# A change to a kernel

A Trainium2 kernel in raw Bass. Each change is traced through the code before it is run; then its result is given, and at the end why.

## The inputs

From the reference program:

~~~python
D_MODEL = 1024
BATCH = 1
SEQ = 256
DEPTH = 1
HEAD_DIM = 64
ROPE_DIM = HEAD_DIM // 4
ROPE_THETA = 500000.0
DIFF_HEADS = 4
DIFF_V_DIM = 2 * HEAD_DIM
NSA_HEADS = 8
NSA_KV_HEADS = 2
NSA_GROUP = NSA_HEADS // NSA_KV_HEADS
N_BRANCH = 3
CMP_BLOCK = 32
CMP_STRIDE = 16
CMP_HIDDEN = 4 * HEAD_DIM
SEL_BLOCK = 64
SEL_TOP_N = 16
WINDOW = 512
D_FF = 2816
Q_BLOCK = 128
SEL_Q_CHUNK = 64
MIX_WIDTH = DIFF_HEADS * DIFF_V_DIM + NSA_HEADS * HEAD_DIM
IN_SIZES = (DIFF_HEADS * 2 * HEAD_DIM, DIFF_HEADS * 2 * HEAD_DIM, DIFF_HEADS * DIFF_V_DIM,
            NSA_HEADS * HEAD_DIM) + (NSA_KV_HEADS * HEAD_DIM,) * 6 + (NSA_HEADS * N_BRANCH,)
IN_WIDTH = sum(IN_SIZES)
EPS = 1e-6
NEG_INF = -1e30
FORCE_SCORE = 1e9
DEPTH_2 = 2
ATTN_HEADS = 16
ATTN_KV_HEADS = 4
ATTN_GROUP = ATTN_HEADS // ATTN_KV_HEADS
ATTN_HEAD_DIM = 64
ATTN_Q_DIM = ATTN_HEADS * ATTN_HEAD_DIM
ATTN_KV_DIM = ATTN_KV_HEADS * ATTN_HEAD_DIM
ATTN_IN_DIM = ATTN_Q_DIM + 2 * ATTN_KV_DIM
WINDOW_2 = 128
def setup_inputs(seed=0):
    out = dict(first_inputs(seed))
    for name, value in second_inputs(seed + 1).items():
        if name != "x":
            out[name + "_2"] = value
    return out
def setup_inputs(seed=0):
    import zlib
    import numpy as np
    out = dict(_drawn_inputs(seed))
    spreads = {}
    factors = {'lambda_k1': 8.0,
     'lambda_q2': 8.0,
     'cmp_pe_k': 8.0,
     'attn_q_gain_2': 7.648,
     'attn_k_gain_2': 8.0,
     'gdn_norm_2': 3.486,
     'ffn_conv_b_2': 5.572,
     'attn_sinks_2': 8.0}
    for name, (base, spread) in spreads.items():
        noise = np.random.default_rng([zlib.crc32(name.encode()), seed]).standard_normal(out[name].shape)
        drawn = base * np.exp(spread * noise) if base else spread * noise
        out[name] = jnp.asarray(drawn.astype(out[name].dtype))
    for name, factor in factors.items():
        out[name] = (out[name] * factor).astype(out[name].dtype)
    return out
~~~

## The kernel

This version passes the check below. Parts that the changes do not touch are left out, as marked.

~~~python
from contextlib import ExitStack
import numpy as _np
import concourse.bass as bass
from concourse import mybir
SEQ, D = 256, 1024
ITEM = 2048
EPS = 1e-6
NEG = -1e30
MIX_Q_ORDER = [0, 4, 1, 5, 2, 6, 3, 7]
ATT_Q_ORDER = [8 * p + 4 * a + j for p in range(2) for j in range(4) for a in range(2)]
ATT_HEADS = [4 * g + h for g in range(4) for h in (0, 2, 1, 3)]
LEVELS = [32, 64]
PARAMS = {"gains": 56, "subln": 1, "gdn_norm": 1, "gdn_conv": 128, "ffn_conv": 144, "ffn_bias": 48, "a_log": 16,
          "dt_bias": 16, "pe": 32, "w2k": 256, "w2v": 128, "lambdas": 256, "qk_gain": 128, "sinks": 16, "small": 448}
CONSTS = {"ident": 128, "causal": 128, "before": 128, "upto": 128, "after": 128, "blocks": 128,
          "neg_eye": 32, "not_below": 32, "cmp_valid": 32, "own_head": 8, "spread": 128, "rope": 32, "inv_freq": 8,
          "ones": 128}
COUNTS = [("ff1", 33), ("mix_in", 15), ("mix_out", 4), ("ff2", 33), ("att_in", 6), ("att_out", 4),
          ("glu1", 36), ("gdn_qkv", 16), ("gdn_z", 8), ("gdn_out", 8), ("glu2", 36)]
FIRST, N_ITEMS = {}, 0
for _name, _n in COUNTS:
# ... lines 22 to 31 stand in the diff
Z_GATE_AT = [6, 9, 13, 20, 25]
Z_SPLIT_AT = [7, 11, 14, 22, 30]
MIX_ORDER = [9, 0, 1, 2, 3, 11, 12, 13, 14, 4, 5, 6, 7, 8, 10]
TURN_AT = [3, 4, 5, 6, 10, 11, 12]
def two_blocks(nc, ins, out):
# ... lines 37 to 39 left out
    with ctx:
# ... lines 41 to 45 left out
        w_hi = sb("w_hi", [128, 3, ITEM], f32r)
# ... lines 47 to 56 left out
        xn = sb("xn", [128, 2, D])
        post_gain = sb("post_gain", [128, D])
        par = sb("par", [128, sum(PARAMS.values())])
        con = sb("con", [128, sum(CONSTS.values())])
# ... lines 61 to 64 left out
        def columns(buffer, table, name):
            at = 0
# ... lines 67 to 80 left out
        ident = C("ident")
        gains = P("gains").rearrange("p (n k) -> p n k", k=8)
        bank = [ctx.enter_context(nc.psum_tensor(f"bank{i}", [128, 512], f32)) for i in range(8)]
        used = [0]
        def room(*shape):
# ... lines 86 to 88 left out
            at = used[0]
# ... lines 90 to 147 left out
        at = [0]
# ... lines 149 to 157 left out
        sumsq = small(4)
        rstd = small(2)
# ... lines 160 to 191 left out
        par_loaded, con_loaded = sem("par_loaded"), sem("con_loaded")
        post_gain_loaded, stored = sem("post_gain_loaded"), sem("stored")
        w_hi_done, w_lo_done, item_done = sem("w_hi_done"), sem("w_lo_done"), sem("item_done")
        dve_step, act_step, pool_step = sem("dve_step"), sem("act_step"), sem("pool_step")
        x_ready = sem("x_ready")
        squares_ready, variance_ready, rstd_ready = sem("squares_ready"), sem("variance_ready"), sem("rstd_ready")
        rows_ready, turned, turned_hi, turned_lo = sem("rows_ready"), sem("turned"), sem("turned_hi"), sem("turned_lo")
        gate_scaled, gate_conv, gate_tanh = sem("gate_scaled"), sem("gate_conv"), sem("gate_tanh")
        hid_ready, hid_hi, hid_lo = sem("hid_ready"), sem("hid_hi"), sem("hid_lo")
        y_done = sem("y_done")
        y_scaled, gate_rows = sem("y_scaled"), sem("gate_rows")
        half_turned, half_hi, half_lo = sem("half_turned"), sem("half_hi"), sem("half_lo")
# ... lines 204 to 234 left out
        d_last, d_solved, r_read_scaled = sem("d_last"), sem("d_solved"), sem("r_read_scaled")
        r_keys, r_new, r_new_copied = sem("r_keys"), sem("r_new"), sem("r_new_copied")
        r_state, r_state_copied, r_read, r_rhs = sem("r_state"), sem("r_state_copied"), sem("r_read"), sem("r_rhs")
        r_out, r_out_read = sem("r_out"), sem("r_out_read")
# ... lines 239 to 242 left out
        HEADS = {"mix_in": [], "att_in": []}
# ... lines 244 to 281 left out
        def turn(name):
            return 4 * TURNS.index(name)
        def halves(name, t, k=0):
            return 8 * HALVED.index(name) + 4 * t + k // 2
        def half_bank(t, k):
            return bank[((0, 1, 6, 7), (2, 3, 0, 1))[t][k // 2]][:, 128 * (k % 2):128 * (k % 2) + 128]
        block = ctx.enter_context(nc.Block())
        def ffn_order(engine, name, tile, down):
            pairs, i0 = FFNS[name][0] // 2, FIRST[name]
            def pair(m, q):
                i = i0 + 2 + 3 * (m - 1)
                tile(2 * m, i, q)
                tile(2 * m + 1, i + 1, q)
                down(m - 1, i + 2, q)
            tile(0, i0, 0)
            tile(1, i0 + 1, 0)
            pair(1, 0)
            looped = (pairs - 2) // 2 - (name == "glu2")
            with engine.Fori(0, looped) as q:
                pair(2, q)
                pair(3, q)
            for m in range(2 + 2 * looped, pairs):
                pair(m, 0)
            down(pairs - 1, i0 + 3 * pairs - 1, 0)
        @block.sync
        def _(sp):
            sp.dma_start(x[:, 0, :], ins["x"][0:128, :]).then_inc(x_loaded[0], 16)
            sp.dma_start(x[:, 1, :], ins["x"][128:256, :]).then_inc(x_loaded[1], 16)
            sp.dma_start(con[:, 0:128], ins["consts"][:, 0:128]).then_inc(con_loaded, 16)
            sp.dma_start(par[:, :], ins["params"]).then_inc(par_loaded, 16)
            sp.dma_start(pos_i[:, :], ins["positions"]).then_inc(par_loaded, 16)
            for s in range(3):
                sp.dma_start(raw[:, s, :], ins["weights"][s]).then_inc(slot_loaded[s], 16)
            sp.wait_ge(con_loaded, 16)
            sp.dma_start(con[:, 128:], ins["consts"][:, 128:]).then_inc(con_loaded, 16)
            with sp.Fori(1, N_ITEMS // 3) as r:
                for s in range(3):
                    sp.wait_ge(w_lo_done, 3 * r + s - 2)
                    item = ins["weights"][bass.ds(3 * r + s, 1), :, :]
                    sp.dma_start(raw[:, s, :], item.rearrange("a p n -> p (a n)")).then_inc(slot_loaded[s], 16)
            for i in range(N_ITEMS // 3 * 3, N_ITEMS):
                sp.wait_ge(w_lo_done, i - 2)
                sp.dma_start(raw[:, i % 3, :], ins["weights"][i]).then_inc(slot_loaded[i % 3], 16)
            for t in range(2):
                sp.wait_ge(x_ready, 2 * len(NORMS) + t - 1)
# ... lines 327 to 329 left out
        def _(pe):
            def exact(to, w, left, start, stop, moving_w=False):
                w_parts, l_parts = w, left
                pairs = [(w_parts[0], l_parts[0]), (w_parts[0], l_parts[1]), (w_parts[1], l_parts[0])]
                for n, (a, b) in enumerate(pairs):
                    lhsT, rhs = (b, a) if moving_w else (a, b)
                    last = nc.tensor.matmul(to, lhsT, rhs, start=start and n == 0, stop=stop and n == 2)
                return last
            def weights(i, a, b):
                return w_hi[:, i % 3, a:b], w_lo[:, i % 3, a:b]
            def left(k, a=0, b=SEQ):
# ... lines 341 to 368 stand in the diff
                name, at = ("gdn_out0", j) if j < 4 else ("gdn_out1", j - 4)
                if j < 6:
                    pe.wait_ge(o_normed, j // 2 + 1)
                else:
                    pe.wait_ge(o_last, 1)
                if j in (4, 5):
                    pe.wait_ge(turned_lo, turn("gdn_out0") + j - 1)
                if j == 3:
                    pe.wait_ge(d_solved, 8)
                if j == 7:
                    pe.wait_ge(r_out_read, 7)
                for k in range(2):
                    for t in range(2):
                        rows = slice(2048 + 128 * (2 * j + k), 2176 + 128 * (2 * j + k))
                        last = nc.tensor.transpose(turned_bank(name, at)[:, 256 * k + 128 * t:256 * k + 128 * t + 128],
                                                   qkv[:, t, rows], ident)
# ... lines 385 to 392 stand in the diff
                    to = bank[4 + f % 4]
                    for part in range(2):
                        for k in range(8):
                            at = 1024 * part + 128 * k
                            if f == 0 and part == 0 and k % 2 == 0:
                                pe.wait_ge(turned_lo, turn(name) + k // 2 + 1)
                            last = exact(to[:, 256 * part:256 * part + 256], weights(i, at, at + 128), left(k),
                                         k == 0, k == 7)
                    last.then_inc(item_done, 1)
# ... lines 402 to 408 left out
                def down(m, i, q):
                    pe.wait_ge(w_lo_done, i + 1 + 6 * q)
                    pe.wait_ge(hid_lo, f0 + 2 * m + 2 + 4 * q)
                    final = m == n_tiles // 2 - 1
                    last = down_rows(m, i, 0)
                    if final:
                        last.then_inc(y_done, 1)
                    if name in BEHIND and m == n_tiles // 2 - 2:
                        return
                    if name in BEHIND and final:
# ... lines 419 to 427 stand in the diff
                                 kk == 0, kk == 7)
                last.then_inc(small_product, 1)
            def turn_small(n, use):
                pe.wait_ge(small_copied, use + 1)
                for t in range(2):
                    last = nc.tensor.transpose(bank[7][:, 32 * t:32 * t + n], small_T[0:n, 128 * t:128 * t + 128],
                                               ident[0:n, 0:n])
# ... lines 435 to 465 stand in the diff
                if b >= len(to):
                    pe.wait_ge(heads_copied, before + b + 1 - len(to))
                for j in range(2):
                    for t in range(2):
                        at = 128 * (2 * b + j)
                        last = nc.tensor.transpose(bank[to[b % len(to)]][:, 256 * j + 128 * t:256 * j + 128 * t + 128],
                                                   proj[:, t, at:at + 128], ident)
# ... lines 473 to 479 left out
            def project_block(i, n, count_before):
                pe.wait_ge(w_lo_done, i + 1)
# ... lines 482 to 484 left out
                last.then_inc(item_done, 1)
            def project_early(name, n, t):
                i = FIRST[name] + n
                pe.wait_ge(w_lo_done, i + 1)
                for kk in range(8):
                    if n == 0 and kk % 2 == 0:
                        pe.wait_ge(half_lo, halves(name, t, kk) + 1)
# ... lines 492 to 494 left out
                if t == 1:
                    last.then_inc(item_done, 1)
# ... lines 497 to 502 left out
            def attention(layer):
                groups, base, units, u_base = GROUPS[layer], GROUPS_BEFORE[layer], UNITS[layer], UNITS_BEFORE[layer]
                def scores(n):
# ... lines 506 to 512 left out
                    for c in range(count):
                        q, k, half_of, _, _, _ = HEADS[layer][h0 + c]
# ... lines 515 to 528 left out
                def values(u):
                    t, h0, count = groups[units[u]]
                    pe.wait_ge(expoT_ready, u_base + u + 1)
                    if layer == "mix_in" and h0 < 8:
                        for c in range(count):
                            _, _, _, v, _, head = HEADS[layer][h0 + c]
# ... lines 535 to 544 left out
                    for c in range(0, count, 2):
                        _, _, _, v, b, head = HEADS[layer][h0 + c]
# ... lines 547 to 559 left out
                for n in range(len(groups)):
# ... lines 561 to 568 left out
                    if layer == "mix_in" and n == 14:
                        for t in range(2):
                            pe.wait_ge(diff_normed, t + 1)
                        for j in range(2):
                            for k in (2 * j, 2 * j + 1):
                                for t in range(2):
                                    at = 256 * (k % 2) + 128 * t
# ... lines 576 to 579 left out
            def mixer_projection():
                first_rows("mix_in")
                for p, b in enumerate(MIX_ORDER):
# ... lines 583 to 587 left out
                    else:
                        kv, part = (b - 11) // 2, (b - 11) % 2
# ... lines 590 to 597 left out
                    if p == 1:
                        project_small(0, 24)
                        pe.wait_ge(c_twice, 1)
                        for kv in range(2):
                            for g in range(2):
                                for t in range(2):
                                    at = 512 * t + 256 * kv + 128 * g
# ... lines 605 to 614 left out
                    if p == 9:
                        pe.wait_ge(c_rows, 2)
                        for kv in range(2):
                            for h in range(2):
                                at = 512 + 256 * kv + 128 * h
# ... lines 620 to 677 left out
            def z_part(n):
                for c in range(z_chunks[0], z_chunks[0] + n):
                    i, t, kk = c // 16, c % 16 // 8, c % 8
                    if c % 16 == 0:
                        pe.wait_ge(w_lo_done, FIRST["gdn_z"] + i + 1)
# ... lines 683 to 689 left out
                    if c % 16 == 15:
                        last.then_inc(item_done, 1)
                z_chunks[0] += n
            def convolved():
                def rows(j):
# ... lines 695 to 703 left out
                def back(j):
# ... lines 705 to 707 left out
                    for n in range(2):
                        for t in range(2):
                            at = 128 * (2 * j + n)
# ... lines 711 to 714 left out
                def block_args():
                    pe.wait_ge(g_qk_copied, 8)
                    pe.wait_ge(a_masks, 1)
                    for t in range(2):
# ... lines 719 to 722 left out
                        nc.tensor.matmul(to[:, :], ident, spread(decay_sum[:, t, :], 32), start=False, stop=True)\
                            .then_inc(a_args, 1)
                def block_grams():
                    pe.wait_ge(g_conv_ready, 14)
                    for q in range(4):
                        for t in range(2):
                            for k in range(8):
                                at = 128 * t + 32 * q
                                rows_of = qkT[:, 8 + k, at:at + 32]
# ... lines 732 to 748 stand in the diff
                        turn_small(32, 1)
                    if k == 3:
                        pe.wait_ge(g_decay, 1)
# ... lines 752 to 934 left out
            pe.wait_ge(con_loaded, 16)
            ffn("ff1")
            pe.wait_ge(setup_done, 3)
            mixer_projection()
            attention("mix_in")
            project_out("mix_out")
            ffn("ff2")
            attention_projection()
# ... lines 943 to 949 stand in the diff
            for t in range(2):
                key_pairs(0, t)
            z_part(80)
# ... lines 953 to 956 left out
            project_out("gdn_out", 2)
            ffn("glu2")
        @block.scalar
        def _(act):
# ... lines 961 to 965 left out
            def split(i, r=0):
                if i >= N_ITEMS:
                    return
                act.wait_ge(slot_loaded[i % 3], 16 * (i // 3 + 1) + 16 * r)
                if i >= 3:
                    act.wait_ge(item_done, i - 2 + 3 * r)
                nc.scalar.activation(w_hi[:, i % 3, :], raw[:, i % 3, :], ACT.Copy).then_inc(w_hi_done, 1)
# ... lines 973 to 989 left out
            def norm_squares(name):
                n = NORMS.index(name)
                for t in range(2):
                    if n == 0:
                        act.wait_ge(x_loaded[t], 16)
                    else:
                        act.wait_ge(x_ready, 2 * n + t - 1)
                    nc.scalar.activation(xn[:, t, :], x[:, t, :], ACT.Square, accum_out=sumsq[:, t:t + 1])\
                        .then_inc(squares_ready, 1)
            def pre_norm(name):
                norm_squares(name)
                n = NORMS.index(name)
                if n == 0:
                    split(0)
                turn_out(name, lambda k: gains[:, n, k:k + 1])
                if n == 0:
                    split(1)
                split(FIRST[name] + 2)
                if n == 0:
# ... lines 1009 to 1015 stand in the diff
                    tanh_of = gate
                    if conv:
                        tap = P("ffn_conv")[:, 72 * (name == "glu2"):72 * (name == "glu2") + 72]
                        bias = P("ffn_bias")[:, 24 * (name == "glu2"):24 * (name == "glu2") + 24]
# ... lines 1020 to 1023 left out
                        act.wait_ge(gate_conv, f0 - 44 + f + 1 + 4 * q)
# ... lines 1025 to 1029 left out
                    act.wait_ge(hid_ready, f0 + f + 1 + 4 * q)
# ... lines 1031 to 1041 left out
            def results_done(name, t):
                if t == 0:
                    act.wait_ge(y_done, RESULTS.index(name) + 1)
                else:
                    act.wait_ge(item_done, FIRST[name] + dict(COUNTS)[name])
            def post_squares(name, both=(0, 1)):
                for y in range(2 * both[0], 2 * both[-1] + 2):
                    results_done(name, y // 2)
                    nc.scalar.activation(xn[:, y // 2, 512 * (y % 2):512 * (y % 2) + 512], bank[y][:, :], ACT.Square,
                                         accum_out=sumsq[:, y:y + 1]).then_inc(y_squares, 1)
            def turn_half(name, t):
                n = NORMS.index(name)
                for k in range(8):
                    if k % 2 == 0:
                        act.wait_ge(half_turned, halves(name, t, k) + 1)
                    last = nc.scalar.activation(aT_hi[:, k, 128 * t:128 * t + 128], half_bank(t, k), ACT.Copy,
                                                scale=gains[:, n, k:k + 1])
                    if k % 2:
                        last.then_inc(half_hi, 1)
            def row_squares(name, t):
                act.wait_ge(x_ready, 2 * NORMS.index(name) + t - 1)
                nc.scalar.activation(xn[:, t, :], x[:, t, :], ACT.Square, accum_out=sumsq[:, t:t + 1])\
                    .then_inc(squares_ready, 1)
            def into_halves(result, name):
                post_squares(result, (0,))
                split(FIRST[name] + 1)
                turn_half(name, 0)
                post_squares(result, (1,))
                split(FIRST[name] + 2)
# ... lines 1071 to 1076 stand in the diff
                for t in range(2):
                    last = nc.scalar.activation(proj[:, t, 256 * block:256 * block + 256],
                                                bank[4 + n % 3][:, 256 * t:256 * t + 256], ACT.Copy,
                                                scale=row_rstd[:, t:t + 1])
                last.then_inc(copied, 1)
            def copy_heads(layer, b, banks):
                scales, before = HEAD_BANKS[layer]
# ... lines 1084 to 1089 left out
                else:
                    at = 2 * b if b < 2 or layer == "att_in" else 2 * b - 4
# ... lines 1092 to 1098 left out
            def mixer_projection():
                for p, b in enumerate(MIX_ORDER):
# ... lines 1101 to 1104 left out
                    if p == 1:
                        for kv in range(2):
                            act.wait_ge(c_turned, kv + 1)
                            rows = bank[kv][:, :].rearrange("p (g c) -> p g c", g=2)
# ... lines 1109 to 1143 left out
            def splits(first, n):
                for i in range(first, first + n):
                    split(i + 3)
# ... lines 1147 to 1149 left out
            def attention(layer):
                groups, base, units, u_base = GROUPS[layer], GROUPS_BEFORE[layer], UNITS[layer], UNITS_BEFORE[layer]
                def exponentials(n):
# ... lines 1153 to 1157 left out
                    for c in range(count):
                        cols = slice(width * c, width * c + width)
# ... lines 1160 to 1241 left out
            def z_gate(i):
                act.wait_ge(item_done, FIRST["gdn_z"] + i + 1)
                nc.scalar.activation(z_silu[:, i, :], bank[3 + 4 * (i % 2)][:, :], ACT.Tanh, scale=0.5)\
                    .then_inc(z_tanh, 1)
            def out_squares(b, t):
                act.wait_ge(r_out_read, 2 * b + 2)
# ... lines 1248 to 1315 left out
            act.wait_ge(par_loaded, 32)
            ffn("ff1")
            into_halves("ff1", "mix_in")
# ... lines 1319 to 1334 stand in the diff
                split(FIRST["gdn_z"] + 3 + i)
                if i == 2:
                    decays_out(0, 0)
# ... lines 1338 to 1342 left out
            for b in range(3):
                delta(b)
            delta_last()
# ... lines 1346 to 1352 stand in the diff
            steps = [0]
            def link(instruction):
                steps[0] += 1
                instruction.then_inc(pool_step, 1)
                pool.wait_ge(pool_step, steps[0])
            def pad_values(heads_before, blocks_before, first):
# ... lines 1359 to 1366 left out
            def power(n, value, result):
                pool.wait_ge(variance_ready, n + 1)
                nc.gpsimd.tensor_tensor(result, value, half[:, 0:1].broadcast_to(result.shape), ALU.pow)\
                    .then_inc(rstd_ready, 1)
            def load_post_gain(n):
                if n:
                    pool.wait_ge(x_ready, 2 * n)
# ... lines 1374 to 1377 left out
            powers = [0]
            def power_of(value, result):
                power(powers[0], value, result)
                powers[0] += 1
            def pre_norm(to=rstd):
                for t in range(2):
                    power_of(rstd[:, t:t + 1], to[:, t:t + 1])
            def post_norm():
                pre_norm()
# ... lines 1387 to 1409 left out
            pool.wait_ge(rstd_ready, 2)
# ... lines 1411 to 1415 left out
            post_norm()
            pre_norm(row_rstd)
            load_post_gain(1)
# ... lines 1419 to 1426 stand in the diff
            norm_heads()
            pad_values(12, 17, 1280)
            pre_norm()
            pre_norm()
# ... lines 1431 to 1440 left out
            nc.gpsimd.tensor_copy(masks[:, 1, :].rearrange("p (h c) -> p h c", h=4), spread(C("after"), 4, 1))
# ... lines 1442 to 1473 left out
        def _(dve):
# ... lines 1475 to 1479 left out
            def split(i, r=0):
                if i >= N_ITEMS:
                    return
                dve.wait_ge(w_hi_done, i + 1 + 3 * r)
                nc.vector.tensor_tensor(w_lo[:, i % 3, :], raw[:, i % 3, :], w_hi[:, i % 3, :].bitcast(f32),
                                        ALU.subtract).then_inc(w_lo_done, 1)
            powers = [0]
            def power_of(instruction):
                powers[0] += 1
                instruction.then_inc(variance_ready, 1)
                dve.wait_ge(rstd_ready, powers[0])
            def turn_out(name, scale, banks=range(4)):
                n = TURNS.index(name)
                hi, lo = (hT_hi, hT_lo) if name == "gdn_out1" else (aT_hi, aT_lo)
                for j in banks:
# ... lines 1495 to 1503 left out
                    last.then_inc(turned_lo, 1)
            def pre_norm(name):
                n = NORMS.index(name)
                for t in range(2):
                    dve.wait_ge(squares_ready, 2 * n + t + 1)
                    power_of(nc.vector.tensor_scalar(rstd[:, t:t + 1], sumsq[:, t:t + 1], 1.0 / D, EPS,
                                                     ALU.mult, ALU.add))
                    nc.vector.tensor_scalar(xn[:, t, :], x[:, t, :], rstd[:, t:t + 1], None, ALU.mult)\
# ... lines 1512 to 1526 stand in the diff
                link(nc.vector.tensor_tensor(r, sumsq[:, 2 * t:2 * t + 1], sumsq[:, 2 * t + 1:2 * t + 2], ALU.add))
                powers[0] += 1
                nc.vector.tensor_scalar(r, r, 1.0 / D / factor ** 2, EPS / factor ** 2, ALU.mult, ALU.add)\
                    .then_inc(variance_ready, 1)
                for h in range(2):
# ... lines 1532 to 1544 stand in the diff
                    if k % 2 == 0:
                        dve.wait_ge(half_hi, halves(name, t, k) + 1)
                    rows = slice(128 * t, 128 * t + 128)
                    last = nc.vector.scalar_tensor_tensor(aT_lo[:, k, rows], half_bank(t, k), gains[:, n, k:k + 1],
                                                          aT_hi[:, k, rows].bitcast(f32), ALU.mult, ALU.subtract)
                    if k % 2:
                        last.then_inc(half_lo, 1)
            def into_halves(name, norm, factor):
# ... lines 1553 to 1559 left out
                for t in range(2):
                    dve.wait_ge(squares_ready, 2 * n + t + 1)
# ... lines 1562 to 1564 left out
            def plain_sum(name):
                for t in range(2):
                    if t == 0:
                        dve.wait_ge(y_done, RESULTS.index(name) + 1)
                    else:
                        dve.wait_ge(item_done, FIRST[name] + dict(COUNTS)[name])
                    nc.vector.tensor_tensor(x[:, t, 0:512], x[:, t, 0:512], bank[2 * t][:, :], ALU.add)
                    nc.vector.tensor_tensor(x[:, t, 512:1024], x[:, t, 512:1024], bank[2 * t + 1][:, :], ALU.add)\
                        .then_inc(x_ready, 1)
            def at_tile(table, f, q, tap):
# ... lines 1575 to 1581 stand in the diff
                    gate, up = bank[4 + f % 4][:, 0:256], bank[4 + f % 4][:, 256:512]
                    g = f_gate[:, f % 2, :]
                    if conv:
                        dve.wait_ge(gate_scaled, f0 - 44 + f + 1 + 4 * q)
                        nc.vector.scalar_tensor_tensor(g[:, 1:256], gate[:, 0:255], at_tile(tap, f, q, 1),
                                                       g[:, 1:256], ALU.mult, ALU.add).then_inc(conv_step, 1)
                        dve.wait_ge(conv_step, f0 - 44 + f + 1 + 4 * q)
# ... lines 1589 to 1591 left out
                    dve.wait_ge(gate_tanh, f0 + f + 1 + 4 * q)
                    nc.vector.scalar_tensor_tensor(f_tanh[:, f % 2, :], f_tanh[:, f % 2, :], 1.0, gate,
                                                   ALU.add, ALU.mult).then_inc(silu_step, 1)
                    dve.wait_ge(silu_step, f0 + f + 1 + 4 * q)
                    nc.vector.scalar_tensor_tensor(f_hid[:, f % 2, :], f_tanh[:, f % 2, :], 0.5, up,
                                                   ALU.mult, ALU.mult).then_inc(hid_ready, 1)
# ... lines 1598 to 1600 left out
                    dve.wait_ge(hid_hi, f0 + f + 1 + 4 * q)
# ... lines 1602 to 1609 left out
            def rope(b, cos, sin):
                v = proj[:, :, 256 * b:256 * b + 256].rearrange("p t (h d) -> p t h d", d=64)
                x1, x2 = v[:, :, :, 0:8], v[:, :, :, 8:16]
                at = 64 * (b % 3)
                parts = [rot[:, a, at:at + 64].rearrange("p (t h d) -> p t h d", t=2, d=8) for a in range(4)]
# ... lines 1615 to 1619 left out
                nc.vector.tensor_tensor(x2, parts[2], parts[3], ALU.add).then_inc(heads_ready, 1)
            def mixer_projection():
                table = C("rope").rearrange("p (f t c) -> p f t c", f=2, t=2)
                for p, b in enumerate(MIX_ORDER):
# ... lines 1624 to 1631 left out
                    if p == 0:
                        dve.wait_ge(rstd_ready, RAW_POWERS["mix_in"])
# ... lines 1634 to 1905 left out
            def lows(b, both=(0, 1)):
                for t in both:
                    dve.wait_ge(d_pairs, 2 * b + t + 1)
                    dve.wait_ge(d_exp, 2 * b + t + 1)
                    pairs = bank[4 * t + 1][:, :].rearrange("p (k a c) -> p k a c", k=2, a=2)
# ... lines 1911 to 1916 left out
            def query_keys(b, t):
                pairs = bank[4 * t + 1][:, :].rearrange("p (k a c) -> p k a c", k=2, a=2)
# ... lines 1919 to 1998 left out
            def set_up():
# ... lines 2000 to 2002 left out
                dve.wait_ge(con_loaded, 32)
# ... lines 2004 to 2006 left out
                for m in (1, 2):
                    rows = masks[:, m, :].rearrange("p (h a c) -> p h a c", h=2, a=2)
                    if m == 2:
                        nc.vector.tensor_copy(rows[:, :, 0, :], spread(C("before"), 2, 1))
                    nc.vector.tensor_copy(rows[:, :, 1, :], spread(C("causal"), 2, 1)).then_inc(setup_done, 1)
                dve.wait_ge(par_loaded, 32)
                pairs = P("lambdas").rearrange("p (a b c) -> p a b c", a=2, b=2)
# ... lines 2014 to 2038 left out
            dve.wait_ge(con_loaded, 16)
            dve.wait_ge(par_loaded, 32)
            ffn("ff1")
            into_halves("mix_in", 0, 0.5)
            mixer_projection()
            attention("mix_in")
# ... lines 2045 to 2051 stand in the diff
            attention("att_in")
# ... lines 2053 to 2062 stand in the diff
            for b in range(3):
                delta(b)
            delta_last()
            dve.wait_ge(o_rstd, 4)
# ... lines 2067 to 2071 left out
            last.then_inc(o_last, 1)
            turn_out("gdn_out1", lambda k: P("gdn_norm"), range(2))
            split(FIRST["gdn_out"] + 3)
# ... lines 2075 to 2081 stand in the diff
    k = w.shape[0] // 128
    return w.reshape(k, 128, w.shape[1] // blocks, blocks).transpose(2, 1, 0, 3)
def _ffn_items(w_gate, w_up, w_down):
# ... lines 2085 to 2088 left out
    down = w_down.reshape(n // 2, 2, 128, D).transpose(0, 2, 1, 3).reshape(n // 2, 128, ITEM)
# ... lines 2090 to 2103 left out
def _heads(cols, order, size=64):
# ... lines 2105 to 2127 left out
def _parameters(a, small):
    def rows(v):
# ... lines 2130 to 2203 left out
~~~

## The check

Each version is built for the chip and then run in the instruction-level simulator with its race detector on. The run must end, and the outputs must be finite and agree with the reference within bounds. A version can fail by a data race, a semaphore race, a deadlock, NaN or inf, wrong values, a read of memory that it has not written, or a refusal by the build. The simulator fills memory that was never written with NaN and refuses most reads of bytes that still belong to an earlier tile.

## Change 1, to the kernel above

~~~diff
--- before.py
+++ after.py
@@ -22,10 +22,10 @@
     FIRST[_name] = N_ITEMS
     N_ITEMS += _n
 FFNS = {"ff1": (22, False, 0), "ff2": (22, False, 22), "glu1": (24, True, 44), "glu2": (24, True, 68)}
-TURNS = ["ff1", "mix_out", "ff2", "att_out", "glu1", "gdn_qkv", "gdn_out0", "gdn_out1", "glu2"]
+TURNS = ["ff1", "mix_out", "att_out", "gdn_out0", "gdn_out1"]
 NORMS = ["ff1", "mix_in", "ff2", "att_in", "glu1", "gdn_qkv", "glu2"]
-BEHIND = {"ff1": "mix_in", "ff2": "att_in"}
-HALVED = ["mix_in", "att_in"]
+BEHIND = {"ff1": "mix_in", "ff2": "att_in", "glu1": "gdn_qkv"}
+HALVED = ["mix_in", "ff2", "att_in", "glu1", "gdn_qkv", "glu2"]
 SCALED_ROWS = ["ff1", "ff2", "glu1", "gdn_qkv", "glu2"]
 RAW_POWERS = {"mix_in": 6, "att_in": 16}
 RESULTS = ["ff1", "mix_out", "ff2", "att_out", "glu1", "gdn_out", "glu2"]
@@ -341,28 +341,24 @@
                 if k >= 8:
                     return hT_hi[:, k - 8, a:b], hT_lo[:, k - 8, a:b]
                 return aT_hi[:, k, a:b], aT_lo[:, k, a:b]
-            def keep_clock(to, n):
-                for _ in range(n):
-                    nc.tensor.matmul(to[:, :], ident, con[:, 0:512], start=True, stop=True)
             def turn_rows(name, source):
                 def turn(t, k):
                     to = turned_bank(name, k // 2)[:, 256 * (k % 2) + 128 * t:256 * (k % 2) + 128 * t + 128]
                     return nc.tensor.transpose(to, source[:, t, 128 * k:128 * k + 128], ident)
-                if name != "ff1":
-                    pe.wait_ge(con_loaded, 32)
-                    keep_clock(bank[4], 8 if name == "ff2" else 4)
                 for t in range(2):
                     pe.wait_ge(rows_ready, 2 * SCALED_ROWS.index(name) + t + 1)
                     for k in range(8):
                         last = turn(t, k)
                         if t == 1 and k % 2:
                             last.then_inc(turned, 1)
-                if name != "ff1":
-                    keep_clock(bank[0], 1)
             def turn_half(name, t):
-                pe.wait_ge(x_ready, 2 * NORMS.index(name) + t - 1)
+                if name in RAW_POWERS:
+                    pe.wait_ge(x_ready, 2 * NORMS.index(name) + t - 1)
+                else:
+                    pe.wait_ge(rows_ready, 2 * SCALED_ROWS.index(name) + t + 1)
                 for k in range(8):
-                    last = nc.tensor.transpose(half_bank(t, k), x[:, t, 128 * k:128 * k + 128], ident)
+                    rows = x if name in RAW_POWERS else xn
+                    last = nc.tensor.transpose(half_bank(t, k), rows[:, t, 128 * k:128 * k + 128], ident)
                     if k % 2:
                         last.then_inc(half_turned, 1)
             def turn_gated(j):
@@ -385,8 +381,31 @@
                 last.then_inc(turned, 1)
             def ffn(name):
                 n_tiles, conv, f0 = FFNS[name]
-                turn_rows(name, xn)
+                if name not in HALVED:
+                    turn_rows(name, xn)
+                def tile_rows(f, i, t):
+                    pe.wait_ge(w_lo_done, i + 1)
+                    for part in range(2):
+                        for k in range(8):
+                            at = 1024 * part + 128 * k
+                            if f == 0 and part == 0 and k % 2 == 0:
+                                pe.wait_ge(half_lo, halves(name, t, k) + 1)
+                            cols = slice(256 * part + 128 * t, 256 * part + 128 * t + 128)
+                            last = exact(bank[4 + f][:, cols], weights(i, at, at + 128),
+                                         left(k, 128 * t, 128 * t + 128), k == 0, k == 7)
+                    return last
                 def tile(f, i, q):
+                    if name in HALVED and f == 0:
+                        turn_half(name, 0)
+                        pe.wait_ge(hid_ready, f0 - 2)
+                        tile_rows(0, i, 0)
+                        turn_half(name, 1)
+                        tile_rows(1, i + 1, 0)
+                        tile_rows(0, i, 1).then_inc(item_done, 1)
+                        return
+                    if name in HALVED and f == 1:
+                        tile_rows(1, i, 1).then_inc(item_done, 1)
+                        return
                     pe.wait_ge(w_lo_done, i + 1 + 6 * q)
                     if f0 + f >= 4:
                         pe.wait_ge(hid_ready, f0 + f - 3 + 4 * q)
@@ -419,9 +438,6 @@
                         down_rows(m - 1, i - 1, 1).then_inc(item_done, 1)
                     down_rows(m, i, 1).then_inc(item_done, 1)
                 ffn_order(pe, name, tile, down)
-            def first_use(i, kk, first):
-                if i == FIRST["gdn_qkv"] and first and kk % 2 == 0:
-                    pe.wait_ge(turned_lo, turn("gdn_qkv") + kk // 2 + 1)
             def project_small(a, b):
                 for kk in range(8):
                     last = exact(bank[7][0:b - a, 0:SEQ], (ws_hi[:, kk, a:b], ws_lo[:, kk, a:b]), left(kk),
@@ -435,31 +451,35 @@
                 last.then_inc(gates_ready, 1)
             def project_out(name, halves=1):
                 parts = 2 * halves
+                def part_rows(h, q, t):
+                    i = FIRST[name] + parts * h + q
+                    pe.wait_ge(w_lo_done, i + 1)
+                    for n in range(4):
+                        kk = 4 * q + n
+                        if h == 0 and halves == 1 and t == 0 and kk % 2 == 0:
+                            pe.wait_ge(turned_lo, turn(name) + kk // 2 + 1)
+                        if h == 0 and halves == 1 and t == 1 and kk == 0:
+                            pe.wait_ge(turned_lo, turn(name) + 3)
+                        if h == 0 and halves == 2 and n == 0 and t == 0:
+                            pe.wait_ge(turned_lo, turn("gdn_out0") + 2 * q + 2)
+                        if q == 0 and halves == 2 and n == 0 and t == 0 and h == 0:
+                            pe.wait_ge(r_read_scaled, 4)
+                        if q == 0 and halves == 2 and n == 0 and t == 0 and h == 1:
+                            pe.wait_ge(r_out_read, 8)
+                        last = exact(bank[2 * t + h][:, :], weights(i, 512 * n, 512 * n + 512),
+                                     left(kk, 128 * t, 128 * t + 128), kk == 0, kk == 8 * halves - 1, True)
+                    return last
                 for h in range(2):
-                    for q in range(parts):
-                        i = FIRST[name] + parts * h + q
-                        pe.wait_ge(w_lo_done, i + 1)
-                        for t in range(2):
-                            for n in range(4):
-                                kk = 4 * q + n
-                                if h == 0 and halves == 1 and t == 0 and kk % 2 == 0:
-                                    pe.wait_ge(turned_lo, turn(name) + kk // 2 + 1)
-                                if h == 0 and halves == 1 and t == 1 and kk == 0:
-                                    pe.wait_ge(turned_lo, turn(name) + 3)
-                                if h == 0 and halves == 2 and n == 0 and t == 0:
-                                    pe.wait_ge(turned_lo, turn("gdn_out0") + 2 * q + 2)
-                                if q == 0 and halves == 2 and n == 0 and t == 0 and h == 0:
-                                    pe.wait_ge(r_read_scaled, 4)
-                                if q == 0 and halves == 2 and n == 0 and t == 0 and h == 1:
-                                    pe.wait_ge(r_out_read, 8)
-                                last = exact(bank[2 * t + h][:, :], weights(i, 512 * n, 512 * n + 512),
-                                             left(kk, 128 * t, 128 * t + 128), kk == 0, kk == 8 * halves - 1, True)
-                            if t == 0 and h == 1 and q == parts - 1:
-                                last.then_inc(y_done, 1)
-                        last.then_inc(item_done, 1)
+                    for q in range(parts - 2 * h):
+                        part_rows(h, q, 0)
+                        part_rows(h, q, 1).then_inc(item_done, 1)
                         if h == 0 and halves == 2 and q < 2:
                             turn_gated(4 + 2 * q)
                             turn_gated(5 + 2 * q)
+                part_rows(1, parts - 2, 0)
+                part_rows(1, parts - 1, 0).then_inc(y_done, 1)
+                part_rows(1, parts - 2, 1).then_inc(item_done, 1)
+                part_rows(1, parts - 1, 1).then_inc(item_done, 1)
             def turn_heads(layer, b, to):
                 before = HEAD_BANKS[layer][1]
                 pe.wait_ge(heads_ready, before + b + 1)
@@ -732,17 +752,36 @@
                                 last = nc.tensor.matmul(bank[5][32 * q:32 * q + 32, 256 * t + 32 * k:256 * t + 32 * k + 32],
                                                         rows_of, rows_of, start=True, stop=True)
                     last.then_inc(a_grams, 1)
-                for k in range(16):
+                def channel_rows(k, t):
+                    i = FIRST["gdn_qkv"] + k
+                    pe.wait_ge(w_lo_done, i + 1)
+                    for n in range(2):
+                        for kk in range(8):
+                            if k == 0 and n == 0 and kk % 2 == 0:
+                                pe.wait_ge(half_lo, halves("gdn_qkv", t, kk) + 1)
+                            at = 256 * kk + 128 * n
+                            last = exact(bank[4 + k][:, 256 * n + 128 * t:256 * n + 128 * t + 128],
+                                         weights(i, at, at + 128), left(kk, 128 * t, 128 * t + 128), kk == 0, kk == 7)
+                    return last
+                def channels(k):
                     pe.wait_ge(w_lo_done, FIRST["gdn_qkv"] + k + 1)
                     if k >= 3:
                         pe.wait_ge(g_conv_ready, k - 2)
                     for n in range(2):
                         for kk in range(8):
                             at = 256 * kk + 128 * n
-                            first_use(FIRST["gdn_qkv"] + k, kk, n == 0)
                             last = exact(bank[4 + k % 3][:, 256 * n:256 * n + 256],
                                          weights(FIRST["gdn_qkv"] + k, at, at + 128), left(kk), kk == 0, kk == 7)
                     last.then_inc(item_done, 1)
+                turn_half("gdn_qkv", 0)
+                channel_rows(0, 0)
+                turn_half("gdn_qkv", 1)
+                channel_rows(1, 0)
+                for k in range(16):
+                    if k < 2:
+                        channel_rows(k, 1).then_inc(item_done, 1)
+                    else:
+                        channels(k)
                     if k == 0:
                         project_small(24, 56)
                     if k == 1:
@@ -943,7 +982,6 @@
             attention("att_in")
             project_out("att_out")
             ffn("glu1")
-            turn_rows("gdn_qkv", xn)
             convolved()
             for t in range(2):
                 decay_rows(0, t)
@@ -1009,7 +1047,8 @@
                     set_up()
             def ffn(name):
                 n_tiles, conv, f0 = FFNS[name]
-                pre_norm(name)
+                if name not in HALVED:
+                    pre_norm(name)
                 def tile(f, i, q):
                     gate = bank[4 + f % 4][:, 0:256]
                     act.wait_ge(item_done, i + 1 + 6 * q)
@@ -1071,6 +1110,22 @@
                 turn_half(name, 1)
                 row_squares(name, 0)
                 row_squares(name, 1)
+            def normed_halves(result, name):
+                post_squares(result, (0,))
+                split(FIRST[name] + 1)
+                row_squares(name, 0)
+                post_squares(result, (1,))
+                turn_half(name, 0)
+                row_squares(name, 1)
+                turn_half(name, 1)
+                split(FIRST[name] + 2)
+            def plain_halves(name):
+                row_squares(name, 0)
+                split(FIRST[name] + 1)
+                turn_half(name, 0)
+                row_squares(name, 1)
+                turn_half(name, 1)
+                split(FIRST[name] + 2)
             def copy_block(layer, i, n, block):
                 act.wait_ge(item_done, i + 1)
                 act.wait_ge(rstd_ready, RAW_POWERS[layer])
@@ -1319,16 +1374,17 @@
             mixer_projection()
             attention("mix_in")
             turn_out("mix_out", nsa_scale, range(2, 4))
-            splits(FIRST["mix_out"], 3)
-            post_squares("mix_out")
+            splits(FIRST["mix_out"], 2)
+            normed_halves("mix_out", "ff2")
             ffn("ff2")
             into_halves("ff2", "att_in")
             attention_projection()
             attention("att_in")
             turn_out("att_out", lambda k: 1.0)
-            splits(FIRST["att_out"], 3)
+            splits(FIRST["att_out"], 2)
+            plain_halves("glu1")
             ffn("glu1")
-            pre_norm("gdn_qkv")
+            plain_halves("gdn_qkv")
             convolved()
             for i in range(5):
                 z_gate(i)
@@ -1346,7 +1402,8 @@
             turn_out("gdn_out1", lambda k: P("gdn_norm"), range(2))
             split(FIRST["gdn_out"] + 3)
             turn_out("gdn_out1", lambda k: P("gdn_norm"), range(2, 4))
-            splits(FIRST["gdn_out"] + 1, 6)
+            splits(FIRST["gdn_out"] + 1, 5)
+            plain_halves("glu2")
             ffn("glu2")
         @block.gpsimd
         def _(pool):
@@ -1419,8 +1476,9 @@
             pad_values(7, 11, 2560)
             for t in range(2):
                 power_of(r16[:, t, 0:4], r16[:, t, 0:4])
-            post_norm()
-            pre_norm()
+            for t in range(2):
+                power_of(rstd[:, t:t + 1], rstd[:, t:t + 1])
+                power_of(rstd[:, t:t + 1], rstd[:, t:t + 1])
             load_post_gain(2)
             post_norm()
             pre_norm(row_rstd)
@@ -1512,15 +1570,13 @@
                         .then_inc(rows_ready, 1)
                 if n == 0:
                     split(0)
-                if name in ("ff2", "glu1", "glu2"):
-                    split(FIRST[name] + 1)
                 turn_out(name, lambda k: gains[:, n, k:k + 1])
                 if n == 0:
                     split(1)
                 split(FIRST[name] + 2)
                 if n == 0:
                     set_up()
-            def add_normed(n, factor, t):
+            def scale_results(n, factor, t):
                 dve.wait_ge(post_gain_loaded, 16 * (n + 1))
                 dve.wait_ge(y_squares, 4 * n + 2 * t + 2)
                 r = rstd[:, t:t + 1]
@@ -1532,13 +1588,47 @@
                     c = slice(512 * h, 512 * h + 512)
                     last = nc.vector.tensor_tensor(xn[:, t, c], bank[2 * t + h][:, :], post_gain[:, c], ALU.mult)
                 last.then_inc(y_scaled, 1)
+                return powers[0]
+            def add_scaled(n, t, root):
+                r = rstd[:, t:t + 1]
                 dve.wait_ge(y_scaled, 2 * n + t + 1)
-                dve.wait_ge(rstd_ready, powers[0])
+                dve.wait_ge(rstd_ready, root)
                 nc.vector.scalar_tensor_tensor(x[:, t, :], xn[:, t, :], r, x[:, t, :], ALU.mult, ALU.add)\
                     .then_inc(x_ready, 1)
-            def post_norm(layer, n, factor):
-                for t in range(2):
-                    add_normed(n, factor, t)
+            def add_normed(n, factor, t):
+                add_scaled(n, t, scale_results(n, factor, t))
+            def scale_rows(name, t):
+                n = NORMS.index(name)
+                dve.wait_ge(squares_ready, 2 * n + t + 1)
+                power_of(nc.vector.tensor_scalar(rstd[:, t:t + 1], sumsq[:, t:t + 1], 1.0 / D, EPS, ALU.mult, ALU.add))
+                nc.vector.tensor_scalar(xn[:, t, :], x[:, t, :], rstd[:, t:t + 1], None, ALU.mult).then_inc(rows_ready, 1)
+            def normed_halves(name, norm, factor):
+                add_normed(norm, factor, 0)
+                split(FIRST[name] + 1)
+                scale_rows(name, 0)
+                root = scale_results(norm, factor, 1)
+                turn_half(name, 0)
+                add_scaled(norm, 1, root)
+                scale_rows(name, 1)
+                turn_half(name, 1)
+                split(FIRST[name] + 2)
+            def plain_halves(result, name):
+                end = FIRST[result] + dict(COUNTS)[result]
+                dve.wait_ge(y_done, RESULTS.index(result) + 1)
+                nc.vector.tensor_tensor(x[:, 0, 0:512], x[:, 0, 0:512], bank[0][:, :], ALU.add)
+                nc.vector.tensor_tensor(x[:, 0, 512:1024], x[:, 0, 512:1024], bank[1][:, :], ALU.add).then_inc(x_ready, 1)
+                if result not in BEHIND:
+                    nc.vector.tensor_tensor(x[:, 1, 0:512], x[:, 1, 0:512], bank[2][:, :], ALU.add)
+                scale_rows(name, 0)
+                split(FIRST[name] + 1)
+                dve.wait_ge(item_done, end)
+                if result in BEHIND:
+                    nc.vector.tensor_tensor(x[:, 1, 0:512], x[:, 1, 0:512], bank[2][:, :], ALU.add)
+                nc.vector.tensor_tensor(x[:, 1, 512:1024], x[:, 1, 512:1024], bank[3][:, :], ALU.add).then_inc(x_ready, 1)
+                turn_half(name, 0)
+                scale_rows(name, 1)
+                turn_half(name, 1)
+                split(FIRST[name] + 2)
             def turn_half(name, t):
                 n = NORMS.index(name)
                 for k in range(8):
@@ -1575,7 +1665,8 @@
                 return table[:, bass.ds(f + 4 * q, 1), tap:tap + 1].rearrange("p a b -> p (a b)")
             def ffn(name):
                 n_tiles, conv, f0 = FFNS[name]
-                pre_norm(name)
+                if name not in HALVED:
+                    pre_norm(name)
                 tap = P("ffn_conv")[:, 72 * (name == "glu2"):72 * (name == "glu2") + 72]
                 tap = tap.rearrange("p (f t) -> p f t", t=3)
                 def tile(f, i, q):
@@ -2045,7 +2136,7 @@
             turn_out("mix_out", nsa_scale, range(2, 4))
             for i in range(FIRST["mix_out"], FIRST["mix_out"] + 2):
                 split(i + 3)
-            post_norm("mix_out", 1, 1.0)
+            normed_halves("ff2", 1, 1.0)
             ffn("ff2")
             into_halves("att_in", 2, 0.5)
             attention_projection()
@@ -2053,10 +2144,9 @@
             turn_out("att_out", lambda k: 1.0)
             for i in range(FIRST["att_out"], FIRST["att_out"] + 2):
                 split(i + 3)
-            plain_sum("att_out")
+            plain_halves("att_out", "glu1")
             ffn("glu1")
-            plain_sum("glu1")
-            pre_norm("gdn_qkv")
+            plain_halves("glu1", "gdn_qkv")
             convolved()
             solve_blocks()
             solve_first()
@@ -2075,7 +2165,7 @@
             turn_out("gdn_out1", lambda k: P("gdn_norm"), range(2, 4))
             for i in range(FIRST["gdn_out"] + 1, FIRST["gdn_out"] + 6):
                 split(i + 3)
-            plain_sum("gdn_out")
+            plain_halves("gdn_out", "glu2")
             ffn("glu2")
             plain_sum("glu2")
 def _pack_columns(w, blocks):
~~~

### Trace

1. Hunks in order.
 - Tables: `TURNS` shrinks to five names, `BEHIND` gains `"glu1": "gdn_qkv"`, `HALVED` grows to six.
 - PE turns: `keep_clock` goes; `turn_half` may take `xn` and wait on `rows_ready`.
 - PE `ffn`: `tile_rows` splits tiles 0 and 1 by row half, in banks 4 and 5.
 - PE `first_use` goes. `project_out` is reordered so that `y_done` comes before the last two t=1 parts.
 - PE `convolved`: channels 0 and 1 by half, banks 4 and 5. The old `turn_rows("gdn_qkv", xn)` goes.
 - ACT: `normed_halves` and `plain_halves`; one fewer leading `splits` after mix_out, att_out and gdn_out.
 - Pool: four powers for mix_out/ff2 interleaved by t.
 - DVE: `scale_results`/`add_scaled`, `scale_rows`, `normed_halves`, `plain_halves`; the call sites follow.

2. Semaphore bases. `halves` gives 8 per name: mix_in 0, ff2 8, att_in 16, glu1 24, gdn_qkv 32, glu2 40. Program order is the same. `turn` gives ff1 0, mix_out 4, att_out 8, gdn_out0 12, gdn_out1 16, again in program order. `SCALED_ROWS` keeps its order. These counts close.

3. `project_out` for mix_out, parts = 2. h=0: (0,0,0), (0,0,1), (0,1,0), (0,1,1); banks 0 and 2 are finished. `range(parts - 2 * h)` is empty for h=1, so then come (1,0,0), (1,1,0) with `y_done`, (1,0,1), (1,1,1). Each bank meets kk 0..7 in order, with start only at kk 0. For gdn_out, parts = 4, h=1 runs q 0 and 1, then 2 and 3 by half. Two items stay open in three slots, and the loading of slot i+1 needs only item i-2. No cycle. DVE's early read of bank 2 for att_out follows `y_done`, which follows the whole of h=0: ordered.

4. Does `normed_halves` for ff2 keep its operands apart? DVE order of powers: result 0, rows 0, result 1, rows 1. Pool's new loop issues rstd[0], rstd[0], rstd[1], rstd[1]: equal. ACT `row_squares("ff2", 0)` waits `x_ready` 2*2+0-1 = 3, the increment of mix_out's t=0 sum, so sumsq 0 and `xn[:,0]` have been read. `post_squares` (1,) writes sumsq 2 and 3; `row_squares` 1 waits `x_ready` 4, after `add_scaled` read `xn[:,1]`. Clean.

5. PSUM for ff2 halves. `half_bank` t=0 uses banks 0, 1, 6, 7; t=1 uses 2, 3, 0, 1. The t=1 transposes wait for `rows_ready` of t=1, and DVE issues that after its own `turn_half(name, 0)`, which waited on `half_hi`; so banks 0 and 1 have been read by both engines. Bank 4 in `tile_rows`: each k loop completes before the next start. The Trainium skill's PSUM page says `first_mm` clears the bits of the whole bank, not the data, so finished groups survive. Item ff2+1: ACT's `split(FIRST[name] + 1)` waits for mix_out item 2, which PE finishes without needing it. No deadlock.

6. Now the new name in `BEHIND`. The code that it turns on in `down`:
 `if name in BEHIND and m == n_tiles // 2 - 2: return`
 and at the final call, `down_rows(m - 1, i - 1, 1).then_inc(item_done, 1)`, followed by `down_rows(m, i, 1).then_inc(item_done, 1)`.
 The design: the second-last down does t=0 only, and the final one catches up t=1. Does the second-last down reach `down` with that Python `m`?

7. Run `ffn_order` by hand.
 - ff1 and ff2: pairs = 11, looped = 9 // 2 = 4. The loop covers pairs 2..9 and `range(10, 11)` leaves pair(10, 0), whose `down(9, ...)` matches 11 - 2 = 9. It returns early, as intended.
 - glu1: n_tiles 24, pairs = 12, looped = 10 // 2 - 0 = 5. The Fori covers pairs 2..11, and `range(12, 12)` is empty. Pair 11 is `pair(3, q)` at q = 4, so its down is called as `down(2, i, q)` with Python m = 2.
 - glu2: looped = 4, but it is not in `BEHIND`.
 The diff does not touch `ffn_order`. So for glu1 the test `m == 10` is never true, and the in-loop down for pair 10 runs its t=1 rows and increments `item_done`.

8. The final call for glu1 is `down(11, i0 + 35, 0)`. `final` is true and `name in BEHIND` holds. Let F = `FIRST["glu1"]`. Entering it, `item_done` reaches F + 35 (items 0..34). PE issues t=0 rows of item 35 with `y_done`, then t=1 rows of item 34 a second time, which takes `item_done` to F + 36, then t=1 rows of item 35, to F + 37. The body of `down_rows` is left out, but its arguments, and the passing ff1 use, make it the accumulation into banks 2 and 3.

9. Who waits on the surplus? DVE `plain_halves("glu1", "gdn_qkv")`: `end` = F + 36, `dve.wait_ge(item_done, end)`, then it reads `bank[2]` and `bank[3]`. That wait is met by the repeated item 34, while the t=1 rows of item 35 are still to be issued. PE writes banks 2 and 3 with nothing ordering it against DVE's reads. The same bank, two engines: the PSUM page calls that a collision.

10. A second unordered pair: ACT's `split(FIRST["gdn_qkv"] + 1)` is item F + 37, same slot as F + 34. It waits `item_done` F + 35, already met by the loop, and then writes `w_hi` in that slot. Its preceding `row_squares` follows only `y_done`. PE's repeated rows of item 34 come after `y_done` and read that slot. Nothing orders them either.

11. Values: pair 10 is added twice into rows 128..255, so the result would be wrong too, and `item_done` stays one ahead through gdn_qkv, gdn_z, gdn_out and glu2. A higher count releases waits early; it does not block any, so no hang arises from it.

12. Remaining places, briefly. `channel_rows(1, 0)` follows `channel_rows(0, 0)`, which waited on half_lo of t=0; banks 4 and 5 match `4 + k % 3`. The glu2 halves follow gdn_out and use the same pattern as glu1's. ACT's `plain_halves` order matches DVE's.

13. Weighing. Up to the end of glu1 the printed lines hold together. There, the combination of `BEHIND` and a loop that swallows pair 11 gives a repeated down and an extra `item_done`. First met are unordered accesses: ACT's rewrite of the weight slot against PE's repeated read, and DVE's read of banks 2 and 3 against PE's last t=1 rows. No schedule has an edge for either, so the race detector should report before the doubled contribution is compared with the reference. The forecast is a data race, wrong values being the runner-up.

Verdict before the run: it fails with a data race (chance of passing: 5 in 100).

### Result

The version failed with a data race.

~~~text
RaceCondition: Single-core race (core 0)
READ(w_hi) without proper synchronization with prior op WRITE(w_hi) which is Activation instruction #584, but this READ is only synchronized with Activation instructions through #583.
Prior Instruction I-8370 : ACT Activation wait:S[item_done]>=R[Activation_tmp_8367] out=[dt.float32r@w_hi_set:[[6144, 128], [1, 2048]]] in=[dt.float32@raw_set:[[6144, 128], [1, 2048]], 0, 1, 0] func=ActivationFunctionType.Copy  update:S[w_hi_done]++1
Current Instruction I-4009 :  PE Matmult out=[dt.float32@bank2_set:[[512, 128], [1, 512]]] in=[dt.float32r@w_hi_set:[[6144, 128], [1, 512]], dt.float32r@hT_hi_set+128:[[2048, 128], [1, 128]]] start_tensor_calc=False stop_tensor_calc=False tile_size=(128, 128) tile_position=(0, 0) 
~~~

## Trying a fix

Steps 7, 8 and 10 found it. PE I-4009 is the repeated t=1 down for item 34, reading `w_hi` into bank2. ACT I-8370, write #584, waits on a register, so it is likely the loop's split of F + 37, rather than the printed `plain_halves` split.

~~~diff
--- before.py
+++ after.py
@@ -297,5 +297,5 @@
             tile(1, i0 + 1, 0)
             pair(1, 0)
-            looped = (pairs - 2) // 2 - (name == "glu2")
+            looped = (pairs - 2) // 2 - (name in ("glu1", "glu2"))
             with engine.Fori(0, looped) as q:
                 pair(2, q)
~~~

With `looped` 4, glu1's loop covers pairs 2 to 9; pairs 10 and 11 follow with their own Python m. Then `down(10)` defers t=1, the final call supplies it once, and `item_done` ends at F + 36. ACT and DVE share the order, so left-out tests of m should likely match too. The risk is a left-out split rule that names ff1 or ff2, or a later fault in the glu2 halves. Chance of passing: 84 in 100.

The patched version passed the check.

The pass confirms the one-line repair, on the simulator only, as the patched version was not run on a chip. It cures the fault: pair 10 defers its t=1 rows and the final call supplies them once. The split rule of the try rested on left-out lines, and the pass bears out only that they suit the new order. All of change 1 stays; one runtime trip becomes unrolled code on each engine that calls `ffn_order`. Testing `pairs` for evenness in the same line would also serve.

## Why change 1 failed

The rule is in the code: the second-last down must return early, tested by `m == n_tiles // 2 - 2`, which needs its true Python `m`. An odd count of pairs, as in ff1 and ff2, leaves that iteration unrolled. glu1's even count did no harm before the change, because "glu1" was not in `BEHIND` and neither test applied to it. A chip would be harmed: the repeated half adds item 129 again or, wholly or in part, the weights of its successor in slot 0 (not run).

The trace in hindsight. The forecast was right, and step 7 decided it. Step 10 reached the right slot and read and named `split(FIRST["gdn_qkv"] + 1)`, which is unordered too but likely not the reported write: that call has r = 0 and a constant wait of 130, so likely the reported write comes from the ffn loop, whose lines are left out. Step 8 rested on the left-out body of `down_rows`; the operands in the message fit it. The bank 2 and 3 race of step 9 and the doubled sum of step 11 were not reported. The patched version has neither: the early return restores one t = 1 pass and a surplus-free count of F + 36. Recounted: F is 95, so F + 34 = 129 and F + 37 = 132, both slot 0.

To carry over. When a name joins a table that enables a test on a Python loop index, run the loop helper for that name's count and check that the tested iteration is unrolled, not folded into a runtime loop.
